# A change to a kernel

A Trainium2 kernel in Tile. Each change is traced through the code before it is run; then its result is given, and at the end why.

## The inputs

From the reference program:

~~~python
D_MODEL = 1024
BATCH = 1
SEQ = 256
DEPTH = 2
HY_WIDTH = 512
HY_SHORT = 3
HY_BANDS = 16
HY_EMB = 1 + 2 * HY_BANDS
HY_FILT = 64
HY_TARGET = 1e-2
HY_FAST_PCT = 0.3
HY_SLOW_PCT = 1.5
S5_WIDTH = 512
S5_GROUP = 16
S5_GROUPS = S5_WIDTH // S5_GROUP
S5_STATE = 64
SSD_WIDTH = 1024
SSD_HEADDIM = 64
SSD_HEADS = SSD_WIDTH // SSD_HEADDIM
SSD_GROUPS = 2
SSD_STATE = 128
SSD_CONV = 5
SSD_CHUNK = 128
FFN_HIDDEN = 2816
FFN_CONV = 3
N_BRANCH = 3
EPS = 1e-6
HY_IN = 3 * HY_WIDTH
SSD_BC = SSD_GROUPS * SSD_STATE
SSD_XBC = SSD_WIDTH + 2 * SSD_BC
GATE_COLS = N_BRANCH * D_MODEL
IN_COLS = HY_IN + S5_WIDTH + SSD_WIDTH + SSD_XBC + 2 * SSD_HEADS + GATE_COLS
IN_SPLITS = (HY_IN,
             HY_IN + S5_WIDTH,
             HY_IN + S5_WIDTH + SSD_WIDTH,
             HY_IN + S5_WIDTH + SSD_WIDTH + SSD_XBC,
             HY_IN + S5_WIDTH + SSD_WIDTH + SSD_XBC + 2 * SSD_HEADS)
kernel_name = 'hybrid_hyena_s5_ssd_encoder'
_first_inputs = setup_inputs
~~~

The reference program's inputs, by name, type and shape:

~~~text
x: float32 [1, 256, 1024]
norm_mix: float32 [2, 1024]
w_in: float32 [2, 1024, 7712]
hy_short_w: float32 [2, 3, 1536]
hy_short_b: float32 [2, 1536]
hy_w1: float32 [2, 33, 64]
hy_b1: float32 [2, 64]
hy_freq: float32 [2, 2, 64]
hy_w2: float32 [2, 64, 64]
hy_b2: float32 [2, 64]
hy_w3: float32 [2, 64, 1024]
hy_decay: float32 [2, 1024]
hy_bias: float32 [2, 512]
s5_a_re: float32 [2, 2, 32, 64]
s5_a_im: float32 [2, 2, 32, 64]
s5_log_dt: float32 [2, 2, 32]
s5_b_re: float32 [2, 2, 32, 64, 16]
s5_b_im: float32 [2, 2, 32, 64, 16]
s5_c_re: float32 [2, 2, 32, 16, 64]
s5_c_im: float32 [2, 2, 32, 16, 64]
s5_d: float32 [2, 512]
s5_w_glu: float32 [2, 512, 512]
s5_b_glu: float32 [2, 512]
ssd_conv_w: float32 [2, 5, 1536]
ssd_conv_b: float32 [2, 1536]
ssd_a_log: float32 [2, 2, 16]
ssd_dt_bias: float32 [2, 2, 16]
ssd_d: float32 [2, 16]
ssd_norm: float32 [2, 1024]
p_a: float32 [2, 512, 1024]
p_b: float32 [2, 512, 1024]
p_c: float32 [2, 1024, 1024]
w_out: float32 [2, 1024, 1024]
norm_ffn: float32 [2, 1024]
ffn_up: float32 [2, 1024, 5632]
ffn_conv_w: float32 [2, 3, 5632]
ffn_conv_b: float32 [2, 5632]
ffn_down: float32 [2, 2816, 1024]
norm_final: float32 [1024]
~~~

## The kernel

This version passes the check below. Parts that the changes do not touch are left out, as marked.

~~~python
import math
from contextlib import ExitStack
import numpy as np
import concourse.bass as bass
import concourse.tile as tile
from concourse import mybir
from concourse._compat import with_exitstack
F32 = mybir.dt.float32
F32R = mybir.dt.float32r
I32 = mybir.dt.int32
AF = mybir.ActivationFunctionType
ALU = mybir.AluOpType
PSUM = bass.MemoryType.PSUM
DRAM = bass.MemoryType.DRAM
P = 128
L = 256
D = 1024
KD = 8
HT = 4
XT = 12
FT = 22
EPS = 1e-6
PV = {}
_off = 0
for _name, _n in (("norm_mix", 8), ("hy_w", 36), ("hy_b", 12), ("hy_bias", 4), ("cv_w", 60), ("cv_b", 12),
                  ("ssd_d", 8), ("ssd_norm", 8), ("norm_ffn", 8), ("ff_w", 132), ("ff_b", 44), ("b_glu", 4)):
    PV[_name] = _off
    _off += _n
NPV = _off
CO = {}
_off = 0
for _name, _n in (("ident", 128), ("ones", 128), ("tri", 256), ("negt", 2), ("wf", 1), ("sgn", 1), ("id4", 32), ("g0", 8)):
    CO[_name] = _off
    _off += _n
NCO = _off
UNITS = {}
_off = 0
for _name, _n in (("xbc", 12), ("s5u", 4), ("hy", 12), ("z", 8), ("ga", 8), ("pa", 4), ("gc", 8), ("pc", 8),
                  ("glu", 2), ("gb", 8), ("pb", 4), ("wout", 8), ("up", 44), ("down", 22)):
    UNITS[_name] = _off
    _off += _n
NUNIT = _off
NFM = 33
RPRI = 20000
RU = 4
RF = 4
FO = ('xzzzzxeszbzeszezeseshbbbxxxxehsxhsexhefshhhhhhhhmkscaacdddddldvdvd', 'xezbzesbebzbxssexeqxxsxxhhhhehsfeszhxezsshhzhhhhmkdzadadlzdddvdvd')
GW = ((1, 'a', 0),)
TB = 1
TBO = 0
SPL = ((1, 'h', 10), (0, 'x', 10), (0, 'x', 11))
EG = 0
EM = 1
WARM = 0
PR = {'unit': 4000, 'split': 2000, 'hy_w': 1000, 'cv_w': 4000, 'ff_w': 4000, 'ssd': 1000, 'gen': 0, 'scaled': 2000, 'run': 20000}
SZ = ()
SX = (1,)
NRAW = 4
NHI = 3
NLO = 4
RSQRT = 1597463007.0
MAGIC = 12582912.0
TWO_PI = 2.0 * math.pi
PI_A = 6.28125
PI_B = 0.0019350051879882812
PI_C = TWO_PI - PI_A - PI_B
PI_F = 3.1415925
@with_exitstack
def encoder(ctx: ExitStack, tc: tile.TileContext, a: dict, out: bass.AP):
    nc = tc.nc
    NL = a["wts"].shape[0]
    pool = lambda name, bufs, **kw: ctx.enter_context(tc.tile_pool(name=name, bufs=bufs, **kw))
    cp = pool("cp", 1)
    wp = pool("wp", 3)
    hp = pool("hp", 1)
    fm = pool("fm", NFM)
    fw = pool("fw", 7)
    sb = pool("sb", 6)
    s5p = pool("s5p", 1)
    sp = pool("sp", 2)
    gp = pool("gp", 1)
    psm = pool("psm", 3, space=PSUM)
    ps5 = pool("ps5", 3, space=PSUM)
    psa = pool("psa", 2, space=PSUM)
    dp = pool("dp", 2, space=DRAM)
    Q = {"S": nc.sync, "A": nc.scalar, "P": nc.gpsimd}
    KTQ, YQ, DKQ, UQ, WQ, RQ = (Q[c] for c in "PAPSSA")
    V, A, T, G = nc.vector, nc.scalar, nc.tensor, nc.gpsimd
    def fmt(name, dt=F32):
        return fm.tile([P, L], dt, tag="fm", name=name)
    def fwt(name, dt=F32):
        return fw.tile([P, 512], dt, tag="fw", name=name)
    def kdt(name):
        return sp.tile([P, 512], F32, tag="R", bufs=3, name=name)
    def sbt(name):
        return sb.tile([P, 512], F32, tag="sb", name=name)
    def s5t(name):
        return s5p.tile([P, L], F32, tag="s5t", bufs=7, name=name)
    def s5w(name):
        return s5p.tile([P, 512], F32, tag="s5w", bufs=5, name=name)
    def ax5(name):
        return ps5.tile([P, 512], F32, tag="p5", name=name)
    def aux(name):
        return psa.tile([P, 512], F32, tag="ax", name=name)
    def mmt(name):
        return psm.tile([P, 512], F32, tag="mm", name=name)
    TAGS = {"a": aux, "5": ax5, "m": mmt}
    def tt(o, x, y, op):
        V.tensor_tensor(out=o, in0=x, in1=y, op=op)
    def stt(o, x, s, y, op0, op1):
        V.scalar_tensor_tensor(out=o, in0=x, scalar=s, in1=y, op0=op0, op1=op1)
    def ts(o, x, s1, s2, op0, op1):
        V.tensor_scalar(out=o, in0=x, scalar1=s1, scalar2=s2, op0=op0, op1=op1)
    def act(o, x, f, **kw):
        A.activation(out=o, in_=x, func=f, **kw)
    MUL, ADD, SUB, MIN, MAX = ALU.mult, ALU.add, ALU.subtract, ALU.min, ALU.max
    cst = cp.tile([P, NCO], F32, name="cst")
    cc = lambda n, w: cst[:, CO[n]:CO[n] + w]
    ident, ones = cc("ident", 128), cc("ones", 128)
    triU, triL = cst[:, CO["tri"]:CO["tri"] + 128], cst[:, CO["tri"] + 128:CO["tri"] + 256]
    dft = cp.tile([P, 3, 512], F32, name="dft")
    pvt = cp.tile([P, NL * NPV], F32, name="pvt")
    xt = [[hp.tile([P, 512], F32, tag=f"xt{c}{hf}", name="xt") for hf in range(2)] for c in range(2)]
    nc.scalar.dma_start(out=cst, in_=a["consts"])
    if WARM:
        wz, wq = sbt("wz"), mmt("warm")
        V.memset(wz, 0.0)
        for _ in range(WARM):
            T.matmul(wq[:, 0:L], lhsT=wz[:, 0:P], rhs=wz[:, 0:L], start=True, stop=True)
    x0 = [fmt("xg") for m in range(KD)]
    for m in range(KD):
        (nc.sync if m % 2 == 0 else nc.scalar).dma_start(out=x0[m], in_=a["xT"][:, m])
    for c in range(2):
        for hf in range(2):
            nc.scalar.dma_start(out=xt[c][hf], in_=a["xtok"][c, :, hf * 512:(hf + 1) * 512])
    nc.scalar.dma_start(out=pvt, in_=a["pvec"])
    def pv(l, n, i):
        c = l * NPV + PV[n] + i
        return pvt[:, c:c + 1]
    def whole(l, u):
        raw = wp.tile([P, 1024], F32, tag="raw", bufs=NRAW, name="raw")
        WQ.dma_start(out=raw, in_=a["wts"][l, u])
        return raw
    def mac_whole(ps, w, acts):
        for k, x in enumerate(acts):
            T.matmul(ps, lhsT=w[:, k * P:(k + 1) * P], rhs=x, start=k == 0, stop=k == len(acts) - 1)
    def unit(l, u):
        raw = whole(l, u)
        hi = wp.tile([P, 1024], F32R, tag="whi", bufs=NHI, name="whi")
        lo = wp.tile([P, 1024], F32R, tag="wlo", bufs=NLO, name="wlo")
        with tc.high_priority(offset=PR["unit"]):
            A.copy(out=hi, in_=raw)
            tt(lo, raw, hi.bitcast(F32), SUB)
        return hi, lo
    def mac(ps, w, ks, acts, first=True, last=True):
        hi, lo = w
        n = len(ks)
        for i, (k, (xh, xl_)) in enumerate(zip(ks, acts)):
            wh = hi[:, k * P:(k + 1) * P]
            T.matmul(ps, lhsT=wh, rhs=xh, start=first and i == 0, stop=False)
            T.matmul(ps, lhsT=wh, rhs=xl_, start=False, stop=False)
        for i, (k, (xh, xl_)) in enumerate(zip(ks, acts)):
            T.matmul(ps, lhsT=lo[:, k * P:(k + 1) * P], rhs=xh, start=False, stop=last and i == n - 1)
    def mac_tok(ps, w, ks, acts, first, last, apart=False):
        hi, lo = w
        n = len(ks)
        for cs in (((0,), (1,)) if apart else ((0, 1),)):
            for i, k in enumerate(ks):
                for c in cs:
                    for j in range(2):
                        T.matmul(ps[c], lhsT=acts[k][j][:, c * P:(c + 1) * P], rhs=hi[:, i * 512:(i + 1) * 512],
                                 start=first and i == 0 and j == 0, stop=False)
            for i, k in enumerate(ks):
                for c in cs:
                    T.matmul(ps[c], lhsT=acts[k][0][:, c * P:(c + 1) * P], rhs=lo[:, i * 512:(i + 1) * 512],
                             start=False, stop=last and i == n - 1)
    def tok_half(l, u0, hf, acts, ps):
        n = len(acts) // 2
        for j in range(n):
            mac_tok(ps, unit(l, u0 + hf * n + j), (2 * j, 2 * j + 1), acts, j == 0, j == n - 1, j == n - 1)
    def raw_group(l, us, acts, tiles):
        ps = [t_[:, :L] for t_ in tiles]
        split_ = isinstance(acts[0], tuple)
        ws = [unit(l, u) if split_ else whole(l, u) for u in us]
        for h_ in range(2):
            for p_, w in zip(ps, ws):
                ks = range(4 * h_, 4 * h_ + 4)
                if split_:
                    mac(p_, w, ks, acts[4 * h_:4 * h_ + 4], first=h_ == 0, last=h_ == 1)
                    continue
                for k in ks:
                    T.matmul(p_, lhsT=w[:, k * P:(k + 1) * P], rhs=acts[k], start=k == 0, stop=k == KD - 1)
        return ps
    def scaled(ps, rsb, name):
        o = fmt(name)
        with tc.high_priority(offset=0):
            tt(o, ps, rsb, MUL)
        return o
    def split(src, name, scale=None, hi=None, lo=None):
        with tc.high_priority(offset=PR["split"]):
            return split_(src, name, scale, hi, lo)
    def split_(src, name, scale=None, hi=None, lo=None):
        hi = fmt(name + "h", F32R) if hi is None else hi
        lo = fmt(name + "l", F32R) if lo is None else lo
        if scale is None:
            A.copy(out=hi, in_=src)
            tt(lo, src, hi.bitcast(F32), SUB)
        else:
            act(hi, src, AF.Copy, scale=scale)
            stt(lo, src, scale, hi.bitcast(F32), MUL, SUB)
        return hi, lo
    def small(name, shape=(P, 32)):
        return sp.tile(list(shape), F32, tag="sm", bufs=22, name=name)
    def pair2(name):
        return sp.tile([P, 2], F32, tag="nm", bufs=6, name=name)
    def newton(ms):
        rs, t_ = pair2("rs"), pair2("rt")
        ri = rs.bitcast(I32)
        ts(ri, ms.bitcast(I32), 1, None, ALU.logical_shift_right, ALU.bypass)
        ts(ri, ri, -1.0, RSQRT, MUL, ADD)
        for _ in range(3):
            tt(t_, rs, rs, MUL)
            stt(t_, t_, -0.5, ms, MUL, MUL)
            stt(rs, t_, 1.5, rs, ADD, MUL)
        return rs
    def rows(rs):
        pb = aux("rb")
        for c in range(2):
            T.matmul(pb[:, c * P:(c + 1) * P], lhsT=rs[:, c:c + 1].broadcast_to([P, P]), rhs=ident,
                     start=True, stop=True)
        return pb[:, 0:L]
    class Rms:
        def __init__(self, n, scale):
            self.n, self.m, self.scale = n, 0, scale
        def add(self, t_):
            with tc.high_priority(offset=RPRI):
                sq = fmt("sq")
                act(sq, t_, AF.Square, scale=self.scale)
                k, n = self.m, self.n
                if k < n - 1:
                    if k == 0:
                        self.acc = sq
                    else:
                        tt(self.acc, self.acc, sq, ADD)
                    sq = self.acc
                if k == n - 2:
                    self.ps = aux("ssq")
                if k >= n - 2:
                    for c in range(2):
# ... lines 250 to 252 left out
        def end(self):
            ms = pair2("ms")
            ts(ms, self.ps[:, 0:2], 1.0 / (P * self.n), EPS, MUL, ADD)
            return newton(ms)
    class Norm:
        def __init__(self, g):
            self.g, self.ssq = g, sp.tile([P, 2, 2], F32, tag="ssq", bufs=2, name="ssq")
            self.xg, self.raw, self.tabs = [None] * KD, [None] * KD, None
            self.gen = []
        def gain(self, m):
            return cc("g0", 8)[:, m:m + 1] if self.g == (0, "norm_mix") else pv(*self.g, m)
        def square(self, c, hf):
            junk = fwt("junk")
            act(junk, xt[c][hf], AF.Square, accum_out=self.ssq[:, hf, c:c + 1])
        def tile_(self, n, t_, m):
            return hp.tile([P, L], F32 if n == "xg" else F32R, tag=f"{t_}{m}", name=n)
        def pair(self, m, src):
            mix = self.g[1] == "norm_mix"
            hi, lo = (self.tile_("xh", "hx", m), self.tile_("xo", "hl", m)) if mix else (fmt("xh", F32R), fmt("xo", F32R))
            self.raw[m] = (hi, lo)
            if src is None:
                x = self.xg[m] = x0[m]
                V.tensor_scalar_mul(x, x, self.gain(m))
                A.copy(out=hi, in_=x)
                tt(lo, x, hi.bitcast(F32), SUB)
                return
            act(hi, src, AF.Copy, scale=self.gain(m))
            stt(lo, src, self.gain(m), hi.bitcast(F32), MUL, SUB)
        def whole(self, m, src):
            x = self.xg[m] = fmt("xg") if self.g[1] == "norm_mix" else self.tile_("xg", "hx", m)
            act(x, src, AF.Copy, scale=self.gain(m))
        def cols(self):
            ms = pair2("ms")
            tt(ms, self.ssq[:, 0], self.ssq[:, 1], ADD)
            ts(ms, ms, 1.0 / D, EPS, MUL, ADD)
            return newton(ms)
    def residual(hf, ps, nm):
        with tc.high_priority(offset=RPRI):
# ... lines 291 to 303 left out
    def norm(l, nm, dt=None):
        with tc.high_priority(offset=RPRI):
            rs = nm.cols()
            rb = rows(rs)
            rsb = sp.tile([P, L], F32, tag="rsb", bufs=1, name="rsb") if dt is not None else fmt("rsb")
            A.copy(out=rsb, in_=rb)
            res = []
            for m in range(KD):
                h = fmt("hn") if dt is None else hp.tile([P, L], F32, tag=f"hh{m}", name="hn")
                tt(h, nm.xg[m], rsb, MUL)
                if dt is not None:
                    q = m % 4
                    T.matmul(dt[0][32 * q:32 * q + 32, 0:L], lhsT=dt[1][:, m], rhs=h, start=m < 4, stop=m >= 4)
                    res.append(h)
                    continue
                hi = hp.tile([P, L], F32R, tag=f"hh{m}", name="hh")
                lo = hp.tile([P, L], F32R, tag=f"hl{m}", name="hl")
                A.copy(out=hi, in_=h)
                tt(lo, h, hi.bitcast(F32), SUB)
                res.append((hi, lo))
            rsh = sp.tile([P, 2], F32, tag="rsh", bufs=1, name="rsh")
            if dt is not None:
                V.tensor_scalar_mul(rsh, rs, 0.5)
            return res, rsb, rsh
    def proj(l, u, h, name, alt=None):
        ps = (alt or mmt)(name)[:, :L]
        if isinstance(h[0], tuple):
            mac(ps, unit(l, u), range(KD), h)
        else:
            mac_whole(ps, whole(l, u), h)
        return ps
    def conv(ps, l, wn, bn, i, taps, nt, name):
        with tc.high_priority(offset=PR[wn]):
            return conv_(ps, l, wn, bn, i, taps, nt, name)
    def conv_(ps, l, wn, bn, i, taps, nt, name):
        o = fmt(name)
        half = taps // 2
        act(o, ps, AF.Identity, scale=pv(l, wn, half * nt + i), bias=pv(l, bn, i))
        for j in range(taps):
            s = j - half
            if s == 0:
                continue
            lo_, hi_ = max(0, -s), min(L, L - s)
            stt(o[:, lo_:hi_], ps[:, lo_ + s:hi_ + s], pv(l, wn, j * nt + i), o[:, lo_:hi_], MUL, ADD)
        return o
    def reduce_sin(o, y, shape, nm):
        k = fmt("rk")[:, 0:shape[1]]
        r = fmt("rr")[:, 0:shape[1]]
        ts(k, y, 1.0 / TWO_PI, MAGIC, MUL, ADD)
        ts(k, k, MAGIC, None, SUB, ALU.bypass)
        stt(r, k, -PI_A, y, MUL, ADD)
        stt(r, k, -PI_B, r, MUL, ADD)
        stt(r, k, -PI_C, r, MUL, ADD)
        ts(r, r, PI_F, -PI_F, MIN, MAX)
        if o is not None:
            act(o, r, AF.Sin)
        return r
    h2 = cp.tile([P, L], F32, name="h2")
    def features():
        hyf = cp.tile([P, 4], F32, name="hyf")
# ... lines 364 to 382 left out
    def filter_loads(l):
        res = []
        for d in range(2):
            cols = slice(d * 512, (d + 1) * 512)
            w3 = fwt("w3")
            nc.scalar.dma_start(out=w3[64 * l:64 * l + 64], in_=a["hy_w3"][64 * l:64 * l + 64, cols])
            dec = fwt("dec")
            nc.scalar.dma_start(out=dec, in_=a["hy_decay"][l:l + 1, cols].broadcast_to([P, 512]))
            res.append((w3, dec))
        return res
    def hyena_filter(l, loads):
# ... lines 394 to 418 left out
        rn = sp.tile([P, HT], F32, tag="rn", name="rn")
        V.reciprocal(out=rn, in_=ps[:, 0:HT])
        hs = []
        for t in range(2):
            hd = fwt("hd")
            tt(hd, hk[t][0], hk[t][1], SUB)
            tt(hk[t][0], hk[t][0], hk[t][1], ADD)
            hs.append((hk[t][0], hd))
        V.memset(hs[0][1][0:1, :], 0.0)
        wf = cst[:, CO["wf"]:CO["wf"] + 1]
        dk = dp.tile([P, 5, 512], F32, tag="dk", bufs=2, name="dk")
        K, kn = {}, {"r0": 0, "s0": 1, "n0": 2, "r1": 3, "s1": 4}
        def save(key):
            DKQ.dma_start(out=dk[:, kn[key]], in_=K[key])
# ... lines 433 to 448 left out
    NG = 32
    s5a = cp.tile([P, 3, NL, NG], F32, name="s5a")
    nc.scalar.dma_start(out=s5a, in_=a["s5a"])
    bbt = [cp.tile([P, 2, 4, 33], F32, name=f"bbt{i}") for i in range(2)]
    for t_ in bbt:
        V.memset(t_, 0.0)
    def cmul(o_r, o_i, xr, xi, yr, yi, t, n):
        t1, t2, t3, t4 = t
        tt(t1, xr, yr, MUL)
        tt(t2, xi, yi, MUL)
        tt(t3, xr, yi, MUL)
        tt(t4, xi, yr, MUL)
        tt(o_r, t1, t2, SUB)
        tt(o_i, t3, t4, ADD)
    def s5_tables(l):
        are, aim, ldt = s5a[:, 0, l], s5a[:, 1, l], s5a[:, 2, l]
# ... lines 465 to 506 left out
        def powers(name, src):
            o = sp.tile([P, 3, NG, 8], F32, tag=name, bufs=1, name=name)
            v = src.rearrange("p r e g -> p r g e")
            im = s5t("im").rearrange("p (g e) -> p g e", e=8)
            for d, sl in ((im, 1), (o[:, 0], 0)):
                A.copy(out=d[0:64], in_=v[0:64, sl])
                A.copy(out=d[64:P], in_=v[64:P, sl, :, ::-1])
            tt(o[:, 1], o[:, 0], im, ADD)
            tt(o[:, 2], im, o[:, 0], SUB)
            return o
        fj = powers("fj", fp)
        zp = powers("zp", pw)
        rho = sp.tile([P, NG], F32, tag="rho", bufs=2, name="rho")
# ... lines 520 to 529 left out
        for q in range(1, 5):
            c1, s1 = small(f"pc{q}"), small(f"ps{q}")
            cmul(c1, s1, c0, s0, c0, s0, t, 1)
            c0, s0 = c1, s1
            rot.append((c0, s0))
        dph = []
        for b in range(4):
# ... lines 537 to 549 left out
            dph.append(dp.tile([P, 2, 8, 32], F32, tag=f"dph{b}", bufs=2, name="dph"))
            DKQ.dma_start(out=dph[b], in_=ph)
        return fj, zp, rho, dph
    def s5_gen(l, b, tabs):
        with tc.high_priority(offset=PR["gen"]):
            return s5_gen_(l, b, tabs)
    def s5_gen_(l, b, tabs):
# ... lines 557 to 561 left out
        bc = gp.tile([P, 4, 4, 16], F32, tag="bc", bufs=2, name="bc")
        nc.scalar.dma_start(out=bc, in_=a["s5bc"][l, b])
        bs = gp.tile([P, 2, 4, 16], F32, tag="bs", bufs=2, name="bs")
        tt(bs, bc[:, 0::2], bc[:, 1::2], ADD)
        dd = gp.tile([P, 16], F32, tag="dd", bufs=2, name="dd")
        nc.scalar.dma_start(out=dd, in_=a["s5dd"][l, b])
        Z = gp.tile([P, 2, 4, 9, 16], F32, tag="Z", bufs=2, name="Z")
# ... lines 569 to 587 left out
        for h2_ in range(2):
# ... lines 589 to 594 left out
            A.copy(out=pq, in_=ps)
            pm.append(pq.rearrange("p (q r n) -> p q r n", q=2, r=2))
        zv = Z[:, :, :, 1:9]
        t_ = v4("gt")
# ... lines 599 to 618 left out
        drk = dp.tile([P, 144], F32, tag="drk", name="drk")
# ... lines 620 to 628 left out
        return pm, Z, kt, rt, ph
    def s5_run(l, b, gen, U, y):
        with tc.high_priority(offset=PR["run"]):
            return s5_run_(l, b, gen, U, y)
    def s5_run_(l, b, gen, U, y):
        pm, Z, kt, rt, ph = gen
        ps = ax5("S")
        psv = ps[:, 0:256].rearrange("p (r n) -> p r n", r=2)
# ... lines 637 to 661 left out
        py = ax5("Y")
# ... lines 663 to 678 left out
    def gelu2(y):
        sq = s5t("gsq")
        act(sq, y, AF.Square, scale=math.sqrt(0.044715))
        stt(sq, sq, 1.0, y, ADD, MUL)
        act(sq, sq, AF.Tanh, scale=math.sqrt(2.0 / math.pi))
        stt(y, sq, 1.0, y, ADD, MUL)
        return y
    def mixers(l, nm):
        wdt = fmt("wdt").rearrange("p (k h) -> p k h", h=32)
        bcs = sp.tile([P, 2, 32], F32, tag="bcs", bufs=1, name="bcs")
# ... lines 689 to 698 left out
        xr = sp.tile([P, 2, 32], F32, tag="d_xr", bufs=1, name="xr")
# ... lines 700 to 702 left out
        U = sp.tile([P, NG, 34], F32, tag="U", bufs=1, name="U")
# ... lines 704 to 707 left out
        for m in range(HT):
            if m < RU:
                u = scaled(ups[m], rsb, "u")
            else:
                ps = proj(l, UNITS["s5u"] + m, hs, "u")
# ... lines 713 to 731 left out
        dh = sp.tile([P, 8], F32, tag="dh", bufs=2, name="dh")
        nh = sp.tile([P, 8], F32, tag="nh", bufs=2, name="nh")
# ... lines 734 to 739 left out
        merged = [[[None] * 2 for _ in range(2)] for _ in range(2)]
        gen, gp_, gq = list(nm.gen), [], []
        sm = lambda n, t_=None: sp.tile([P, 2, 32], F32, tag="d_" + (t_ or n), bufs=1, name=n)
        e, z_, z2, dt = (sm(n) for n in ("e", "z_", "z2", "dt"))
# ... lines 744 to 766 left out
        drc = dp.tile([2, 16, 2, P], F32, tag="drc", name="drc")
# ... lines 768 to 774 left out
        csn = sp.tile([P, 2, 2, 16], F32, tag="csn", bufs=1, name="csn")
# ... lines 776 to 778 left out
        for c in range(2):
            T.matmul(pt[:, 128 + 16 * c:144 + 16 * c], lhsT=ones, rhs=av[:, c, 16 * c:16 * c + 16], start=True,
                     stop=True)
            tt(ob[:, c], pt[:, 128 + 16 * c:144 + 16 * c], csn[:, c, c], ADD)
        dsub = small("dsub", (P, 2, 16))
        tt(dsub, csn[:, 1], csn[:, 0], SUB)
        def mix(kind, i, u, name):
            if (l, kind, i) not in SPL:
                return proj(l, u, hs, name)
            ps = proj(l, u, nm.raw, name)
            o = fmt(name)
            with tc.high_priority(offset=PR["scaled"]):
                tt(o, ps, rsb, MUL)
            return o
        def z(m):
            ps = mix("z", m, UNITS["z"] + m, "z")
            th = fmt("thz")
            if l in SZ:
                act(th, ps, AF.Silu)
            else:
                act(th, ps, AF.Tanh, scale=0.5)
                stt(th, th, 1.0, ps, ADD, MUL)
            szs.append(th)
        def s5(b):
            if b % 2 == 0:
                g2.append(sp.tile([P, L], F32, tag="yb5", bufs=4, name="yb"))
            s5_run(l, b, gen[b], U, g2[-1])
            if b % 2:
                gelu2(g2[-1])
        def xbc(i):
            ps = mix("x", i, UNITS["xbc"] + i, "xbc")
            c = conv(ps, l, "cv_w", "cv_b", i, 5, XT, "cv")
            if l in SX:
                act(c, c, AF.Silu)
                return c
            th = fmt("th")
            act(th, c, AF.Tanh, scale=0.5)
            stt(c, th, 1.0, c, ADD, MUL)
            return c
        def scores():
            for g in range(2):
                Bt, Ct = BC[g], BC[2 + g]
                for c in range(2):
                    ps = aux("sc")
                    T.matmul(ps[:, :L], lhsT=Bt[:, c * P:(c + 1) * P], rhs=Ct, start=True, stop=True)
                    su = sp.tile([P, 3, P], F32, tag=f"su{g}{c}", bufs=1, name="su")
                    dg, of = ps[:, c * P:(c + 1) * P], ps[:, (1 - c) * P:(2 - c) * P]
                    stt(su[:, 0], dg, q, triU, MUL, MUL)
                    stt(su[:, 1], dg, q, triL, MUL, MUL)
                    act(su[:, 2], of, AF.Copy, scale=q)
                    S[g, c] = su
        def filt():
            if l == 0:
                features()
            flt.append(hyena_filter(l, loads or filter_loads(l)))
        def hyena(i):
            ps = mix("h", i, UNITS["hy"] + (i - 8 if i >= 8 else i if i >= 4 else i + 8), "hy")
            hy[i] = conv(ps, l, "hy_w", "hy_b", i, 3, XT, "hc")
        def hymix():
            dk, rn = flt[0]
            for m in range(HT):
                tt(hy[4 + m], hy[8 + m], hy[4 + m], MUL)
            sT = []
            for t in range(2):
                ps = aux("sT")
                for m in range(HT):
                    T.transpose(ps[:, m * P:(m + 1) * P], hy[4 + m][:, t * P:(t + 1) * P], ident)
                s_ = fwt("sTs")
                A.copy(out=s_, in_=ps)
                sT.append(s_)
            Y = {}
            for f in range(2):
                pr, pi = aux("Sr"), aux("Si")
                for n, ps in ((0, pr), (1, pi)):
                    for t in range(2):
                        o = t * 256 + f * P
                        T.matmul(ps, lhsT=dft[:, n, o:o + P], rhs=sT[t], start=t == 0, stop=t == 1)
                K = {}
                for k, key in enumerate(("r", "s", "n")[:3 - f]):
                    K[f"{key}{f}"] = kdt("K")
                    DKQ.dma_start(out=K[f"{key}{f}"], in_=dk[:, 3 * f + k])
                K.setdefault("n1", K.get("r1"))
                yr, yi, t1 = fwt("Yr"), fwt("Yi"), fwt("Yt")
                tt(yr, pr, K[f"r{f}"], MUL)
                tt(t1, pi, K[f"s{f}"], MUL)
                tt(yr, yr, t1, SUB)
                t1 = fwt("Yt")
                tt(yi, pr, K[f"s{f}"], MUL)
                tt(t1, pi, K[f"n{f}"], MUL)
                tt(yi, yi, t1, ADD)
                Y[f], Y[2 + f] = yr, yi
            for m in range(HT):
                ps = aux("yh")
                for f in range(4):
                    T.matmul(ps[:, :L], lhsT=Y[f][:, m * P:(m + 1) * P],
                             rhs=dft[:, 2 * (f // 2), (f % 2) * 256:(f % 2) * 256 + 256], start=f == 0, stop=f == 3)
                act(hy[4 + m], hy[4 + m], AF.Copy, scale=pv(l, "hy_bias", m))
                stt(hy[4 + m], ps[:, :L], rn[:, m:m + 1], hy[4 + m], MUL, ADD)
                tt(hy[4 + m], hy[4 + m], hy[m], MUL)
                ya.append(split(hy[4 + m], "ya"))
        def xkeys():
            for c in range(2):
                row = []
                for hf in range(2):
                    ps = aux("xT")
                    for m in range(4):
                        T.transpose(ps[:, m * P:(m + 1) * P], X2[4 * hf + m][:, c * P:(c + 1) * P], ident)
                    xk_ = fwt("xk")
                    act(xk_, ps, AF.Copy, scale=1.0 if l in SX else 0.5)
                    row.append(xk_)
                xk.append(row)
        def gates(branch, hf):
            with tc.high_priority(offset=0):
                ps = [mmt("gt") for _ in range(2)]
                full = (l, branch, hf) in GW
                if full:
                    for j in range(4):
                        w = whole(l, UNITS["g" + branch] + 4 * hf + j)
                        for i in range(2):
                            for c in range(2):
                                T.matmul(ps[c], lhsT=h[2 * j + i][:, c * P:(c + 1) * P], rhs=w[:, i * 512:(i + 1) * 512],
                                         start=j == 0 and i == 0, stop=j == 3 and i == 1)
                else:
                    tok_half(l, UNITS["g" + branch], hf, nm.raw, ps)
                res = []
                for c in range(2):
                    res.append([fmt("thg") for _ in range(2)])
                    for q in range(2):
                        act(res[-1][q], ps[c][:, q * L:(q + 1) * L], AF.Tanh, scale=0.5 if full else rsh[:, c:c + 1])
                return res
        def merge(branch, acts, hf, th=None):
            th = th or gates(branch, hf)
            pp = [TAGS[t_]("pp") for t_ in {"a": "mm", "b": "mm", "c": ("mm", "55")[hf]}[branch]]
            tok_half(l, UNITS["p" + branch], hf, acts, pp)
            for c in range(2):
                for q in range(2):
                    t_ = th[c][q]
                    stt(t_, t_, 1.0, pp[c][:, q * L:(q + 1) * L], ADD, MUL)
                    if branch == "a":
                        merged[hf][c][q] = t_
                    elif branch == "c":
                        stt(merged[hf][c][q], t_, rs[:, c:c + 1], merged[hf][c][q], MUL, ADD)
                    else:
                        tt(merged[hf][c][q], merged[hf][c][q], t_, ADD)
        sp_ = lambda n: sb.tile([P, 512], F32R, tag="sb", name=n)
        s5r = lambda n: s5p.tile([P, 512], F32R, tag="s5w", bufs=5, name=n)
        yc, rms = [], []
        def ssd_pair(hp_):
            with tc.high_priority(offset=PR["ssd"]):
                ssd_pair_(hp_)
        def ssd_pair_(hp_):
            g = hp_ // 4
            py = aux("py")
            R, heads = [], (2 * hp_, 2 * hp_ + 1)
            for hd in heads:
                R.append(sp.tile([P, 512], F32, tag="R", bufs=3, name="R").rearrange("p (d c x) -> p d c x", d=2, c=2))
                RQ.dma_start(out=R[-1], in_=drc[:, hd:hd + 1].rearrange("d h c x -> h d c x").broadcast_to([P, 2, 2, P]))
            for c in range(2):
                Ms = []
                for hd, R_ in zip(heads, R):
                    M = sp.tile([P, L], F32, tag="M", bufs=3, name="M")
                    Ms.append(M)
                    dg, of = M[:, c * P:(c + 1) * P], M[:, (1 - c) * P:(2 - c) * P]
                    stt(dg, R_[:, 1, c], dsub[:, c, hd:hd + 1], R_[:, 0, c], ADD, MIN)
                    act(dg, dg, AF.Exp, bias=csn[:, 0, c, hd:hd + 1])
                    w_ = sp.tile([P, P], F32, tag="w_", bufs=3, name="w_")
                    act(w_, S[g, c][:, 1], AF.Copy, scale=dt[:, c, 16 + hd:17 + hd])
                    stt(w_, S[g, c][:, 0], dt[:, c, hd:hd + 1], w_, MUL, ADD)
                    tt(dg, w_, dg, MUL)
                    act(of, R_[:, c, 1 - c], AF.Exp, bias=ob[:, c, hd:hd + 1])
                    stt(of, of, dt[:, c, 16 * c + hd:16 * c + hd + 1], S[g, c][:, 2], MUL, MUL)
                for h2_, hd in enumerate(heads):
                    T.matmul(py[64 * h2_:64 * h2_ + 64, :L],
                             lhsT=xk[c][hd // 8][:, (hd % 8) * 64:(hd % 8) * 64 + 64], rhs=Ms[h2_],
                             start=c == 0, stop=c == 1)
            y = X2[hp_]
            stt(y, y, dh[:, hp_:hp_ + 1], py[:, :L], MUL, ADD)
            tt(y, y, szs[hp_], MUL)
            t_ = (sp_ if hp_ < 5 else s5r)("yc")
            yc.append(split(y, "yc", nh[:, hp_:hp_ + 1], t_[:, 0:L], t_[:, L:2 * L]))
            if hp_ == 0:
                rms.append(Rms(8, 1.0 if l in SZ else 0.5))
            rms[0].add(y)
        def glu():
            gg = [split(x, "gb", 0.5) for x in g2]
            bh = small("bh", (P, 4))
            cg = l * NPV + PV["b_glu"]
            V.tensor_scalar_mul(bh, pvt[:, cg:cg + 4], 0.5)
            for m in range(HT):
                if m % 2 == 0:
                    w = unit(l, UNITS["glu"] + m // 2)
                ps = mmt("glu")[:, :L]
                mac(ps, w, range(4 * (m % 2), 4 * (m % 2) + 4), gg)
                th = fmt("thb")
                act(th, ps, AF.Tanh, scale=0.5, bias=bh[:, m:m + 1])
                stt(th, th, 1.0, g2[m], ADD, MUL)
                yb.append(split(th, "yb", 0.25))
        fill = {
            "z": [lambda m=m: z(m) for m in range(8)],
            "b": [lambda m=m: BC.__setitem__(m, xbc(8 + m)) for m in range(4)] + [scores],
            "x": [lambda m=m: X2.__setitem__(m, xbc(m)) for m in range(8)],
            "k": [xkeys],
            "f": [filt],
            "h": [lambda i=i: hyena(i) for i in (8, 9, 10, 11, 4, 5, 6, 7, 0, 1, 2, 3)],
            "m": [hymix],
            "v": [lambda f=f: merge("b", yb, f, gq.pop(0) if gq else None) for f in range(2)],
            "a": [lambda f=f: merge("a", ya, f, gp_.pop(0) if gp_ else None) for f in range(2)],
            "p": [lambda f=f: gp_.append(gates("a", f)) for f in range(2)],
            "q": [lambda f=f: gq.append(gates("b", f)) for f in range(2)],
            "l": [glu],
            "c": [lambda f=f: gc.append(gates("c", f)) for f in range(2)],
            "e": [lambda b=b: gen.append(s5_gen(l, b, tabs)) for b in range(len(nm.gen), 8)],
        }
        fill["s"] = [lambda b=b: s5(b) for b in range(8)]
        fill["d"] = [lambda p_=p_: ssd_pair(p_) for p_ in range(8)]
        for t_ in FO[l]:
            fill[t_].pop(0)()
            if t_ == "b" and len(fill[t_]) == 1:
                fill[t_].pop(0)()
        assert not any(v for k_, v in fill.items() if k_ not in "cpq")
        while len(gc) < 2:
            gc.append(gates("c", len(gc)))
        rs = rms[0].end()
        mg = []
        def merged_pairs(ms):
            for m in ms:
                if m % 2 == 0:
                    ps = aux("mT")
                hf, q, r = m // 4, m // 2 % 2, m % 2
                for c in range(2):
                    T.transpose(ps[:, r * L + c * P:r * L + (c + 1) * P], merged[hf][c][q][:, r * P:(r + 1) * P], ident)
                mg.append(split(ps[:, r * L:(r + 1) * L], "mg", 0.5))
        nm = Norm((l, "norm_ffn"))
        merge("c", yc, 0, gc[0])
        if EM:
            merged_pairs(range(4))
        merge("c", yc, 1, gc[1])
        if not EM:
            merged_pairs(range(4))
        wo = [[mmt("wo"), mmt("wo")], [mmt("wo"), ax5("wo")]]
        for h_ in range(2):
            for hf in range(2):
                for j in (2 * h_, 2 * h_ + 1):
                    if (h_, hf, j) == (0, 1, 1):
                        merged_pairs(range(4, 8))
                    mac_tok(wo[hf], unit(l, UNITS["wout"] + 4 * hf + j), (2 * j, 2 * j + 1), mg, j == 0, j == 3, j == 3)
                if h_:
                    residual(hf, wo[hf], nm)
        return nm
    def ffn_up(l, nm):
        h, rsb, _ = norm(l, nm)
        acts = []
        wide = {}
        VAL = [TAGS[c] for c in "55a"]
        def hi_slot(m):
            if m < 4:
                return sp.tile([P, L], F32R, tag="yb5", bufs=4, name="ach")
            if m < 7:
                return sp.tile([P, L], F32R, tag="M", bufs=3, name="ach")
            if m < 13:
                k, n, tag, bufs, w = (m - 7) // 2, (m - 7) % 2, "R", 3, 512
            elif m < 17:
                k, n, tag, bufs, w = 9, m - 13, "U", 1, 1024
            else:
                return None
            if k not in wide:
                wide[k] = sp.tile([P, w], F32R, tag=tag, bufs=bufs, name="ach")
            return wide[k][:, n * L:(n + 1) * L]
        ups = raw_group(l, [UNITS["up"] + u for u in range(RF)], nm.raw, [(mmt, ax5)[u % 2]("up") for u in range(RF)])
        for m in range(FT):
            r = 2 * m < RF
            ps = scaled(ups[2 * m], rsb, "up") if r else proj(l, UNITS["up"] + 2 * m, h, "up")
            gt = conv(ps, l, "ff_w", "ff_b", m, 3, 2 * FT, "fg")
            act(gt, gt, AF.Silu)
            ps = scaled(ups[2 * m + 1], rsb, "up") if r else proj(l, UNITS["up"] + 2 * m + 1, h, "up", VAL[m % len(VAL)])
            vl = conv(ps, l, "ff_w", "ff_b", FT + m, 3, 2 * FT, "fv")
            tt(gt, gt, vl, MUL)
            acts.append(split(gt, "ac", hi=hi_slot(m)))
        return acts
    def ffn_down(l, acts):
        nm = Norm((l + 1, "norm_mix") if l + 1 < NL else None)
        if TB and nm.g:
            with tc.high_priority(offset=TBO):
                nm.tabs = s5_tables(l + 1)
                nm.gen = [s5_gen(l + 1, b, nm.tabs) for b in range(EG)]
        for hf in range(2):
            ps = [mmt("dn"), mmt("dn") if hf == 0 else ax5("dn")]
            tok_half(l, UNITS["down"], hf, acts, ps)
            residual(hf, ps, nm)
        return nm
    nm = Norm((0, "norm_mix"))
    with tc.high_priority(offset=RPRI):
        for m in range(KD):
            nm.pair(m, None)
        for c in range(2):
            for hf in range(2):
                nm.square(c, hf)
    for l in range(NL):
        nm = mixers(l, nm)
        acts = ffn_up(l, nm)
        nm = ffn_down(l, acts)
    with tc.high_priority(offset=RPRI):
        gf = [fwt("gf") for _ in range(2)]
        for hf in range(2):
            nc.scalar.dma_start(out=gf[hf], in_=a["nf"][:, hf * 512:(hf + 1) * 512].broadcast_to([P, 512]))
        os_ = {}
        for hf in range(2):
            for c in range(2):
                os_[hf, c] = fwt("o")
                (V if hf == 0 else G).tensor_tensor(out=os_[hf, c], in0=xt[c][hf], in1=gf[hf], op=MUL)
        rs = nm.cols()
        for (hf, c), o in os_.items():
            if hf == c:
                act(o, o, AF.Copy, scale=rs[:, c:c + 1])
            else:
                V.tensor_scalar_mul(o, o, rs[:, c:c + 1])
            (nc.scalar if hf == c else nc.sync).dma_start(out=out[c, :, hf * 512:(hf + 1) * 512], in_=o)
def _constants():
    f64 = np.float64
    t = np.arange(L)
    ang = 2 * np.pi * np.outer(t, np.arange(256)) / 512.0
    cos, sin = np.cos(ang), np.sin(ang)
    ny = (-1.0) ** t
    sins = sin.copy()
    sins[:, 0] = ny
    sint = sin.T.copy()
    sint[0] = ny
    tri = np.triu(np.ones((128, 128)))
    two = lambda m: m.reshape(2, 128, -1).transpose(1, 0, 2).reshape(128, -1)
    negt = -(np.arange(L, dtype=np.float32) / np.float32(L - 1)).reshape(2, 128).T
    wf = np.full((128, 1), 2 / 512.0)
    wf[0] = 1 / 512.0
    sgn = np.repeat([1.0, -1.0], 64)[:, None]
    c = np.concatenate([np.eye(128), np.ones((128, 128)), tri, tri.T, negt, wf, sgn, np.tile(np.eye(32), (4, 1))], 1).astype(np.float32)
    dft = np.stack([two(cos), two(sins), two(sint)], 1)
    pos = np.arange(L, dtype=np.float32)
    bands = np.linspace(1e-4, 15, 16, dtype=np.float32)
    an = (np.float32(2.0 * math.pi / L) * pos[:, None]) * bands[None, :]
    z = np.concatenate([(pos / np.float32(L - 1))[:, None], np.cos(an), -np.sin(an)], 1).astype(np.float32)
    return c, dft.astype(np.float32), z.T
def _pack(w):
    k, m = w.shape
    return w.reshape(k // P, P, m // P, P).transpose(2, 1, 0, 3)
def _rows(w):
    return w.reshape(-1, 2, P, 2, 512).transpose(3, 0, 2, 1, 4)
def _layout(i):
    NL = i["w_in"].shape[0]
    c, dft, zT = _constants()
    col = lambda v: v.reshape(-1, P).T
    pvs = []
    for l in range(NL):
        taps = lambda w: np.concatenate([col(w[j]) for j in range(w.shape[0])], 1)
        parts = [col(i["norm_mix"][l]), taps(i["hy_short_w"][l]), col(i["hy_short_b"][l]), col(i["hy_bias"][l]),
                 taps(i["ssd_conv_w"][l]), col(i["ssd_conv_b"][l]), col(np.repeat(i["ssd_d"][l], 64)),
                 col(i["ssd_norm"][l]), col(i["norm_ffn"][l]), taps(i["ffn_conv_w"][l]), col(i["ffn_conv_b"][l]),
                 col(i["s5_b_glu"][l])]
        pvs.append(np.concatenate(parts, 1))
    wts = np.empty((NL, NUNIT, P, 1024), np.float32)
    wdt = np.empty((NL, P, KD, 32), np.float32)
    for l in range(NL):
        w = i["w_in"][l]
        hy, su, z, xb, dt, ga = np.split(w, np.cumsum([1536, 512, 1024, 1536, 32]), axis=1)
        def put(name, arr):
            arr = arr.reshape(-1, P, 1024)
            n = arr.shape[0]
            wts[l, UNITS[name]:UNITS[name] + n] = arr.reshape(n, P, 1024)
        put("xbc", _pack(xb))
        wdt[l] = dt.reshape(KD, P, 32).transpose(1, 0, 2)
        put("s5u", _pack(su))
        put("hy", _pack(np.concatenate([hy[:, 1024:], hy[:, 512:1024], hy[:, :512]], 1)))
        put("z", _pack(z))
        put("ga", _rows(ga[:, :D]))
        put("gb", _rows(ga[:, D:2 * D]))
        put("gc", _rows(ga[:, 2 * D:]))
        pair = lambda w_: _pack(w_).reshape(-1, 2, P, 512).transpose(0, 2, 1, 3)
        put("pa", _rows(i["p_a"][l]))
        put("pb", _rows(i["p_b"][l]))
        put("pc", _rows(i["p_c"][l]))
        put("glu", pair(i["s5_w_glu"][l]))
        put("wout", _rows(i["w_out"][l]))
        up = _pack(i["ffn_up"][l]).reshape(2, FT, P, 1024).transpose(1, 0, 2, 3)
        put("up", up.reshape(44, P, 1024))
        put("down", _rows(i["ffn_down"][l]))
    rows = lambda v: v.reshape(NL * 64, -1)
    pad = lambda v: np.concatenate([v, np.zeros((P - v.shape[0],) + v.shape[1:], np.float32)], 0)
    hyf = pad(np.concatenate([rows(i["hy_b1"]), rows(i["hy_freq"][:, 0]), rows(i["hy_b2"]), rows(i["hy_freq"][:, 1])], 1))
    w1 = i["hy_w1"].transpose(1, 0, 2).reshape(33, NL * 64)
    w1 = np.concatenate([w1, np.zeros((33, P - NL * 64), np.float32)], 1)
    dn = lambda v: v.transpose(1, 3, 0, 2).reshape(P, NL, 32)
    ldt = np.broadcast_to(i["s5_log_dt"][..., None], (NL, 2, 32, 64))
    s5a = np.stack([dn(i["s5_a_re"]), dn(i["s5_a_im"]), dn(ldt)], 1)
    bt = lambda v: v.transpose(0, 1, 3, 2, 4).reshape(NL, P, 8, 4, 16)
    ct = lambda v: v.transpose(0, 1, 4, 2, 3).reshape(NL, P, 8, 4, 16)
    bc = np.stack([bt(i["s5_b_re"]), bt(i["s5_b_im"]), ct(i["s5_c_re"]), ct(i["s5_c_im"])], 0)
    bc = bc.transpose(1, 3, 2, 0, 4, 5)
    dd = np.zeros((NL, 8, 4, 32, 16), np.float32)
    dv = i["s5_d"].reshape(NL, 8, 4, 16)
    for q in range(16):
        dd[:, :, :, 2 * q + 1, q] = dv[..., q]
    ba = np.stack([i["ssd_dt_bias"].reshape(NL, 32), i["ssd_a_log"].reshape(NL, 32)], 1)
    x = i["x"]
    return {
        "xT": x[0].T.reshape(8, P, L).transpose(1, 0, 2), "xtok": x[0].reshape(2, P, D), "nf": i["norm_final"].reshape(1, D), "consts": np.concatenate([c, col(i["norm_mix"][0])], 1), "dft": dft, "pvec": np.concatenate(pvs, 1), "wts": wts,
        "hyf": hyf, "zw": np.concatenate([zT, w1], 1), "hy_w2": pad(rows(i["hy_w2"]).reshape(NL * 64, 64)),
        "hy_w3": pad(i["hy_w3"].reshape(NL * 64, 1024)), "hy_decay": i["hy_decay"], "s5a": s5a, "s5bc": bc,
        "s5dd": dd.reshape(NL, 8, P, 16), "ssd_ba": ba, "wdt": wdt,
    }
def kernel(**inputs):
    import concourse.bacc as _bacc
    import concourse.tile as _tile
    from concourse import mybir as _mybir
    from concourse.bass_utils import run_bass_kernel_spmd as _run
    ins = {k: np.ascontiguousarray(v) for k, v in _layout({k: np.asarray(v) for k, v in inputs.items()}).items()}
    nc = _bacc.Bacc("TRN2", target_bir_lowering=False, num_devices=1, dynamic_dma_scratch_size=8192)
    arrays, aps = {}, {}
    for name, v in ins.items():
        arrays[f"in_{name}_dram"] = v
        aps[name] = nc.dram_tensor(f"in_{name}_dram", v.shape, _mybir.dt.from_np(v.dtype), kind="ExternalInput").ap()
    o = nc.dram_tensor("out_0_dram", (2, P, D), F32, kind="ExternalOutput").ap()
# ... lines 1198 to 1203 left out
~~~

## The check

Each version is built for the chip and then run in the instruction-level simulator with its race detector on. The run must end, and the outputs must be finite and agree with the reference within bounds. A version can fail by a data race, a semaphore race, a deadlock, NaN or inf, wrong values, a read of memory that it has not written, or a refusal by the build. The simulator fills memory that was never written with NaN and refuses most reads of bytes that still belong to an earlier tile. Tile gives a tile its slot at its first write; tiles of one tag take their slots in the order in which the code first writes them, while other ready work may be reordered; a deadlock over slots is found when the kernel is built.

## Change 1, to the kernel above

~~~diff
--- before.py
+++ after.py
@@ -40,7 +40,7 @@
     UNITS[_name] = _off
     _off += _n
 NUNIT = _off
-NFM = 33
+NFM = 29
 RPRI = 20000
 RU = 4
 RF = 4
@@ -91,7 +91,7 @@
     def fwt(name, dt=F32):
         return fw.tile([P, 512], dt, tag="fw", name=name)
     def kdt(name):
-        return sp.tile([P, 512], F32, tag="R", bufs=3, name=name)
+        return sp.tile([P, 512], F32, tag="R", bufs=4, name=name)
     def sbt(name):
         return sb.tile([P, 512], F32, tag="sb", name=name)
     def s5t(name):
@@ -931,12 +931,12 @@
             py = aux("py")
             R, heads = [], (2 * hp_, 2 * hp_ + 1)
             for hd in heads:
-                R.append(sp.tile([P, 512], F32, tag="R", bufs=3, name="R").rearrange("p (d c x) -> p d c x", d=2, c=2))
+                R.append(sp.tile([P, 512], F32, tag="R", bufs=4, name="R").rearrange("p (d c x) -> p d c x", d=2, c=2))
                 RQ.dma_start(out=R[-1], in_=drc[:, hd:hd + 1].rearrange("d h c x -> h d c x").broadcast_to([P, 2, 2, P]))
             for c in range(2):
                 Ms = []
                 for hd, R_ in zip(heads, R):
-                    M = sp.tile([P, L], F32, tag="M", bufs=3, name="M")
+                    M = sp.tile([P, L], F32, tag="M", bufs=5, name="M")
                     Ms.append(M)
                     dg, of = M[:, c * P:(c + 1) * P], M[:, (1 - c) * P:(2 - c) * P]
                     stt(dg, R_[:, 1, c], dsub[:, c, hd:hd + 1], R_[:, 0, c], ADD, MIN)
@@ -1034,9 +1034,9 @@
             if m < 4:
                 return sp.tile([P, L], F32R, tag="yb5", bufs=4, name="ach")
             if m < 7:
-                return sp.tile([P, L], F32R, tag="M", bufs=3, name="ach")
+                return sp.tile([P, L], F32R, tag="M", bufs=5, name="ach")
             if m < 13:
-                k, n, tag, bufs, w = (m - 7) // 2, (m - 7) % 2, "R", 3, 512
+                k, n, tag, bufs, w = (m - 7) // 2, (m - 7) % 2, "R", 4, 512
             elif m < 17:
                 k, n, tag, bufs, w = 9, m - 13, "U", 1, 1024
             else:
~~~

### Trace

1. The hunks in order. `NFM` goes 33→29, so tag `fm` loses four [P,256] slots (1 KiB each per partition). `kdt` and the `R` tile in `ssd_pair_` go to bufs=4 (+2 KiB). `M` goes 3→5 (+2 KiB). `hi_slot` repeats the new `M` and `R` counts. No index, PSUM tag or semaphore changes.

2. Space: −4·1024 + 1·2048 + 2·1024 = 0 bytes per partition. The SBUF total is unchanged.

3. Do the borrowed slots still serve `hi_slot`? m=4..6 takes three of five `M`. m=7..12 gives k=0,0,1,1,2,2, so three of four `R`. Shapes are unchanged and every declaration of a tag agrees. This closes.

4. Does `ffn_up` fit 29 `fm` slots? At m=21 the low parts of 0..20 are 21 tiles, and the high parts of 17..20 are 4, making 25. `gt` and `vl` make 27, and the new high and low parts make 29 even with `vl` unreleased. It fits exactly.

5. Layer 0, `FO[0]` at `m`: X2 8, szs 8, hy 12 = 28. The first loop of `hymix` frees hy[8..11], leaving 24. `ya.append(split(...))` adds two, and each m frees two. After it: X2 8, szs 8, ya 8 = 24.

6. Then `k s c a a c`. `c` adds four `thg`: 28. The two `a` add eight: 36 against 29. Does that already stop? `tt(y, y, szs[hp_], MUL)` in `ssd_pair_` comes before any `fm` write of that pair, so later `d` work that is ready may run early and free szs. Pairs 0..6 can do so: seven tiles, 36−7 = 29.

7. Can pair 7 run early too? `Rms.add` at k=6 takes `self.ps = aux("ssq")`, whose first write uses `sq`, an `fm` tile still queued. `py` of pair 7 is a later tile of the same tag `ax`, so it must follow. Only seven can be freed early. The seven are enough: `merge("a", ...)` for the second half runs its matmuls and the eight ya tiles go. The second `c` then makes X2 8 + szs[7] 1 + merged 8 + gc 8 = 25.

8. Five `d` follow. sq(0) stays as `self.acc`; each later `sq` is added and released. Squares 0..4 free X2[0..4]. Held: X2[5..7] 3, szs[7] 1, merged 8, gc 8, acc 1 = 21.

9. Next is `l`. `gg = [split(x, "gb", 0.5) for x in g2]` takes two `fm` tiles for each of four g2 entries: 8, total 29. The pool is full. `th = fmt("thb")` for m=0 is the thirtieth tile.

10. What can free a slot?
   - gg: `mac(ps, w, ..., gg)` reads all eight tiles in each of four m. `ps = mmt("glu")` has three banks, so m=0,1,2 run; m=3 needs the bank of m=0, which is released only after `act(th, ps, AF.Tanh, ...)` and the other readers, and that act needs the missing slot.
   - X2[5], X2[6]: held for `act(sq, t_, AF.Square, ...)`, whose `sq` is first written after `thb` in tag order.
   - szs[7], X2[7]: pair 7 waits behind `ssq` in tag `ax` (step 7), which needs sq(6).
   - gc: read by `merge("c", ...)`, which needs all yc, including pair 7.
   - merged: released only after the same `merge("c", ...)` and the transposes.
   - acc: ends with the last square.
   Every holder leads back to `thb`. The cycle is closed.

11. Does the old count escape? With 33, `thb` is the 30th and the first `yb` pair makes 32, so `ps` of m=0 is free, m=3 runs, and gg leaves. This agrees with the passing version. Running fewer early pairs holds more szs, so no other order helps.

12. Layer 1: at `m` the count is X2 8 + szs 6 + gq 4 + hy 12 = 30, but the products into hy[4..7] free hy[8..11] early. In its `glu` gc is not yet held, so `thb` gets its slot. The left-out lines of `s5_run_`, `hyena_filter` and `residual` may hold more `fm` tiles, never fewer of those counted.

13. Weighing: space and borrowed slots hold, and no ordering of accesses is altered. The fault is the slot cycle in layer 0's `glu` between `fm`, `mm` and `ax`, met on every schedule that keeps tag order. The forecast is a deadlock found when the kernel is built.

Verdict before the run: it deadlocks (chance of passing: 10 in 100).

### Result

The version deadlocked.

~~~text
DeadlockException: Deadlock detected!
Tile bc_7506 (needed by I-7507, InstDMACopy from kernel.py::563) is waiting for a slot of tag 'bc' (without tag= or offset=, a tile's tag is its name) of pool 'gp' (bufs=2); all of that tag's slots are held by bc_7235, bc_7357.
Tile dd_7510 (needed by I-7511, InstDMACopy from kernel.py::567) is waiting for a slot of tag 'dd' (without tag= or offset=, a tile's tag is its name) of pool 'gp' (bufs=2); all of that tag's slots are held by dd_7239, dd_7361.
Tile glu_3435 (needed by I-3436, InstMatmult from kernel.py::160) is waiting for a slot of tag 'mm' of pool 'psm' (bufs=3); all of that tag's slots are held by glu_3369, glu_3389, glu_3415.
Tile thb_3382 (needed by I-3383, InstActivation from kernel.py::115) is waiting for a slot of tag 'fm' of pool 'fm' (bufs=29); all of that tag's slots are held by cv_1740, cv_1906, cv_2076, gbh_3345, gbh_3349, gbh_3353, gbh_3357, gbl_3346, gbl_3350, gbl_3354, gbl_3358, sq_3131, thg_2743, thg_2744, thg_2747, thg_2748, thg_2825, thg_2826, thg_2829, thg_2830, thg_2949, thg_2950, thg_2953, thg_2954, thg_3073, thg_3074, thg_3077, thg_3078, thz_1257.
Tile whi_3548 (needed by I-3550, InstTensorCopy from kernel.py::152) is waiting for a slot of tag 'whi' (without tag= or offset=, a tile's tag is its name) of pool 'wp' (bufs=3); all of that tag's slots are held by whi_3411, whi_3512, whi_3530.
Tile raw_3694 (needed by I-3695, InstDMACopy from kernel.py::142) is waiting for a slot of tag 'raw' (without tag= or offset=, a tile's tag is its name) of pool 'wp' (bufs=4); all of that tag's slots are held by raw_3546, raw_3564, raw_3592, raw_3610.
If the tiles on a line above must be live at the same time, raise bufs= for their tag or give some of them another tag.
  line 1198, in kernel: with _tile.TileContext(nc, schedule_with_timeline_sim=True) as tc:
~~~

## Why change 1 failed

Another version passed the same check. Against the failing version:

~~~diff
--- before.py
+++ after.py
@@ -40,11 +40,11 @@
     UNITS[_name] = _off
     _off += _n
 NUNIT = _off
-NFM = 29
+NFM = 33
 RPRI = 20000
 RU = 4
 RF = 4
-FO = ('xzzzzxeszbzeszezeseshbbbxxxxehsxhsexhefshhhhhhhhmkscaacdddddldvdvd', 'xezbzesbebzbxssexeqxxsxxhhhhehsfeszhxezsshhzhhhhmkdzadadlzdddvdvd')
+FO = ('xzzezzxszzesezesbzesxhbexbxxhbxxssehhefhshhhhhhhmksdcaacdlddddvdvd', 'ezbzesbbzebxssexxqxexhsxehsxhhhfezshxezshhszhhhhmckdaddzaddlzdvdvd')
 GW = ((1, 'a', 0),)
 TB = 1
 TBO = 0
@@ -52,7 +52,7 @@
 EG = 0
 EM = 1
 WARM = 0
-PR = {'unit': 4000, 'split': 2000, 'hy_w': 1000, 'cv_w': 4000, 'ff_w': 4000, 'ssd': 1000, 'gen': 0, 'scaled': 2000, 'run': 20000}
+PR = {'unit': 1000, 'split': 2000, 'hy_w': 2000, 'cv_w': 4000, 'ff_w': 4000, 'ssd': 20000, 'gen': 0, 'scaled': 20000, 'run': 20000}
 SZ = ()
 SX = (1,)
 NRAW = 4
@@ -91,7 +91,7 @@
     def fwt(name, dt=F32):
         return fw.tile([P, 512], dt, tag="fw", name=name)
     def kdt(name):
-        return sp.tile([P, 512], F32, tag="R", bufs=4, name=name)
+        return sp.tile([P, 512], F32, tag="R", bufs=3, name=name)
     def sbt(name):
         return sb.tile([P, 512], F32, tag="sb", name=name)
     def s5t(name):
@@ -931,12 +931,12 @@
             py = aux("py")
             R, heads = [], (2 * hp_, 2 * hp_ + 1)
             for hd in heads:
-                R.append(sp.tile([P, 512], F32, tag="R", bufs=4, name="R").rearrange("p (d c x) -> p d c x", d=2, c=2))
+                R.append(sp.tile([P, 512], F32, tag="R", bufs=3, name="R").rearrange("p (d c x) -> p d c x", d=2, c=2))
                 RQ.dma_start(out=R[-1], in_=drc[:, hd:hd + 1].rearrange("d h c x -> h d c x").broadcast_to([P, 2, 2, P]))
             for c in range(2):
                 Ms = []
                 for hd, R_ in zip(heads, R):
-                    M = sp.tile([P, L], F32, tag="M", bufs=5, name="M")
+                    M = sp.tile([P, L], F32, tag="M", bufs=3, name="M")
                     Ms.append(M)
                     dg, of = M[:, c * P:(c + 1) * P], M[:, (1 - c) * P:(2 - c) * P]
                     stt(dg, R_[:, 1, c], dsub[:, c, hd:hd + 1], R_[:, 0, c], ADD, MIN)
@@ -1034,9 +1034,9 @@
             if m < 4:
                 return sp.tile([P, L], F32R, tag="yb5", bufs=4, name="ach")
             if m < 7:
-                return sp.tile([P, L], F32R, tag="M", bufs=5, name="ach")
+                return sp.tile([P, L], F32R, tag="M", bufs=3, name="ach")
             if m < 13:
-                k, n, tag, bufs, w = (m - 7) // 2, (m - 7) % 2, "R", 4, 512
+                k, n, tag, bufs, w = (m - 7) // 2, (m - 7) % 2, "R", 3, 512
             elif m < 17:
                 k, n, tag, bufs, w = 9, m - 13, "U", 1, 1024
             else:
~~~

`NFM` 33→29 starves tag `fm`. When layer 0 reaches `glu`, the message's holders are three `cv` (likely X2[5..7]), one `thz`, one `sq` (`self.acc`), sixteen `thg` (merged and gc) and eight `gbh`/`gbl`: 3+1+1+16+8 = 29. `thb_3382` would be the thirtieth.

It can get no slot. The eight gb tiles wait for the fourth `mac`, whose bank `glu_3435` needs one of `mm`'s three. The oldest, `glu_3369`, is freed only by `act(th, ps, AF.Tanh, ...)`, which writes `thb`. The X2 tiles, `sq_3131` and `thz_1257` (the last through `ssq` in tag `ax`) wait for later `sq` tiles, queued behind `thb` in tag order. The `thg` tiles wait for merges that need all of `yb` or `yc`. The cycle rests on tag order and the code's uses; the `bc`, `dd`, `whi` and `raw` lines are likely consequences.

`NFM = 33` cures it, a real slot and not a silenced check. In the older passing order `thb` was likewise the thirtieth of 33. The new `FO` does not help here: with two pairs before `l`, and pairs 2 to 6 freeing their szs early, the count is 6+1+1+16+8 = 32, and `thb` takes the 33rd. Restoring `R` and `M` does not touch the cycle.

On a chip. The build stops while the instructions are being ordered, so no program exists and nothing reaches a chip.

The trace in hindsight. Steps 8 to 10 decided it: 21 held plus eight gb tiles is 29, and the message lists exactly that set and the `mm` wait. Step 10's "and the other readers" is false: the Tanh `act` is the sole reader of each `glu` bank; `stt` reads `th` and `g2[m]`. Its "acc: ends with the last square" is off by one: under `if k < n - 1` the last add into `self.acc` is at k=6, so acc waits for the seventh square, which is still queued behind `thb`. Step 12's "gc is not yet held, so thb gets its slot" does not follow: X2 5 + szs 4 + acc 1 + merged 8 + gq 4 + gg 8 is 30, and it fits only if at least two of pairs 3 to 6 free their szs early; if all four do, 26 are held and `thb` is the 27th. That is not run, since layer 0 jams first. The early freeing in steps 6 and 7 is borne out by the single `thz` left. Step 12 leaves the omitted lines open.

To carry over. When slots are moved from a shared tag to others, count the live tiles of that tag at each point of the written order, and check whether the next first write must come before every release, including through a second tag such as the PSUM banks.
